# A change to a kernel

A Trainium2 kernel in Tile for eight cores. Each change is traced through the code before it is run; then its result is given, and at the end why.

## The inputs

From the reference program:

~~~python
D_MODEL = 1024
BATCH = 1
SEQ = 4096
DEPTH = 1
CHUNK = 64
N_MIXERS = 4
HEAD_DIM = 64
W_MIX = D_MODEL
N_HEADS = W_MIX // HEAD_DIM
N_KV_HEADS = 4
KV_W = N_KV_HEADS * HEAD_DIM
SWA_WINDOW = 128
SWA_PREV_CHUNKS = SWA_WINDOW // CHUNK - 1
CHUNK_PREV = 8
REL_CLIP = 128
CONV_WIDTH = 3
N_MEM = 256
MEM_HEADS = 4
MEM_HEAD_DIM = 128
MEM_W = MEM_HEADS * MEM_HEAD_DIM
BRANCH_W = W_MIX + MEM_W
DECAY_LORA = 64
ICLR_LORA = 64
RWKV_HEADS = N_HEADS
RWKV_HEAD_DIM = HEAD_DIM
GN_EPS = 64e-5
NORM_EPS = 1e-6
NEG_INF = -1e30
P_A = 3 * W_MIX
P_B = W_MIX + 2 * KV_W
P_C = 3 * W_MIX
P_D = 3 * W_MIX + DECAY_LORA + ICLR_LORA
P_MIX = (P_A, P_B, P_C, P_D)
kernel_name = 'interleaved_chunk_causal_hybrid_trunk'
_drawn_inputs = setup_float32
def setup_float32(seed: int = 0) -> dict:
    key = jax.random.key(0)
    ks = jax.random.split(key, 26)
    f32 = jnp.float32
    def nrm(k, shape, scale):
        return jax.random.normal(k, shape, f32) * scale
    n_a, n_b, n_c, n_d = _n_of(0), _n_of(1), _n_of(2), _n_of(3)
    extra = BRANCH_W + MEM_W
    return {
        'x': nrm(ks[0], (BATCH, SEQ, D_MODEL), 1.0),
        'mem': nrm(ks[1], (BATCH, N_MEM, D_MODEL), 1.0),
        'pre_norm': 1.0 + nrm(ks[2], (DEPTH, D_MODEL), 0.1),
        'post_norm': 1.0 + nrm(ks[3], (DEPTH, D_MODEL), 0.1),
        'mem_norm': 1.0 + nrm(ks[4], (DEPTH, D_MODEL), 0.1),
        'w_mem_kv': nrm(ks[5], (DEPTH, D_MODEL, 2 * MEM_W), D_MODEL ** -0.5),
        'w_out': nrm(ks[6], (DEPTH, BRANCH_W, D_MODEL), BRANCH_W ** -0.5),
        'w_in_a': nrm(ks[7], (n_a, D_MODEL, P_A + extra), D_MODEL ** -0.5),
        'conv_a': nrm(ks[8], (n_a, CONV_WIDTH, W_MIX), CONV_WIDTH ** -0.5),
        'w_in_b': nrm(ks[9], (n_b, D_MODEL, P_B + extra), D_MODEL ** -0.5),
        'sinks_b': nrm(ks[10], (n_b, N_HEADS), 1.0),
        'w_in_c': nrm(ks[11], (n_c, D_MODEL, P_C + extra), D_MODEL ** -0.5),
        'relbias_c': nrm(ks[12], (n_c, N_HEADS, 2 * REL_CLIP + 1), 0.5),
        'w_in_d': nrm(ks[13], (n_d, D_MODEL, P_D + extra), D_MODEL ** -0.5),
        'mu_d': jax.random.uniform(ks[14], (n_d, P_D), f32, 0.0, 1.0),
        'w0_d': jax.random.uniform(ks[15], (n_d, W_MIX), f32, -2.0, 4.0),
        'w2_d': nrm(ks[16], (n_d, DECAY_LORA, W_MIX), DECAY_LORA ** -0.5),
        'a0_d': nrm(ks[17], (n_d, W_MIX), 0.5),
        'a2_d': nrm(ks[18], (n_d, ICLR_LORA, W_MIX), ICLR_LORA ** -0.5),
        'kk_d': 0.85 + nrm(ks[19], (n_d, W_MIX), 0.1),
        'ka_d': 1.0 + nrm(ks[20], (n_d, W_MIX), 0.1),
        'rk_d': nrm(ks[21], (n_d, W_MIX), 0.1),
        'lnw_d': 1.0 + nrm(ks[22], (n_d, W_MIX), 0.1),
        'lnb_d': nrm(ks[23], (n_d, W_MIX), 0.02),
    }
def setup_float32(seed=0):
    import zlib
    import numpy as np
    out = dict(_drawn_inputs(seed))
    spreads = {}
    factors = {'mem_norm': 7.083}
    for name, (base, spread) in spreads.items():
        noise = np.random.default_rng([zlib.crc32(name.encode()), seed]).standard_normal(out[name].shape)
        drawn = base * np.exp(spread * noise) if base else spread * noise
        out[name] = __import__('jax').numpy.asarray(drawn.astype(out[name].dtype))
    for name, factor in factors.items():
        out[name] = (out[name] * factor).astype(out[name].dtype)
    return out
def setup_inputs():
    return {k: jnp.asarray(v).astype(jnp.bfloat16) for k, v in setup_float32(0).items()}
~~~

## The kernel

This version passes the check below.

~~~python
from contextlib import ExitStack
import numpy as np
import concourse.bass as bass
from concourse import mybir
from concourse.libnrt import PhysicalAddress, get_dma_mask_from_physical, logical_to_physical_core_id
from concourse.masks import make_identity
BF = mybir.dt.bfloat16
F32 = mybir.dt.float32
ACT = mybir.ActivationFunctionType
ALU = mybir.AluOpType
AX = mybir.AxisListType
ENG = mybir.EngineType
GROUPS = [list(range(8))]
def input_shard_spec():
    ranks = ("core_a", "core_b", "hbm")
    return {"x": (None, ranks, None), "w_mem_kv": (None, None, ranks)}
def route_to_rank0(arm):
    base = arm.logical - arm.logical % 8
    phys = [logical_to_physical_core_id(base + r, arm.node_id_4) for r in range(8)]
    masks = [get_dma_mask_from_physical(phys[r], phys[0]) for r in range(8)]
    rank = arm.logical % 8
    counts = [bin(m).count("1") for m in masks]
    return rank, PhysicalAddress.from_phys(phys[0], node_id=arm.node_id_4), masks[rank], counts
def kernel(tc, ins, outs):
    nc = tc.nc
    out = outs[0][0]
    x = ins["x"][0]
    D, NK, TC = 1024, 8, 256
    w_in = ins["w_in_a"][0].rearrange("(k p) n -> p k n", p=128)
    w_out = ins["w_out"][0].rearrange("(k p) n -> p k n", p=128)
    w_kv = ins["w_mem_kv"][0].rearrange("(k p) n -> p k n", p=128)
    OFF = {"b": 0, "c": 1024, "u": 2048, "g": 3072, "q": 4608}
    SCALE = 128.0 ** -0.5
    EPS = 1e-6
    table = np.zeros((8, 128, 10), np.float32)
    for r in range(8):
        if r:
            table[r, :, r - 1] = 1
        table[r, :, 8 if r < 4 else 9] = 1
    rank_table = nc.inline_tensor(table.reshape(1024, 10), name="rank_table")
    with (
        tc.tile_pool(name="const", bufs=1) as const,
        tc.tile_pool(name="weights", bufs=1) as wpool,
        tc.tile_pool(name="acts", bufs=1) as acts,
        tc.tile_pool(name="work", bufs=2) as work,
        tc.tile_pool(name="small", bufs=4) as small,
        tc.tile_pool(name="psum", bufs=8, space=bass.MemoryType.PSUM) as psp,
    ):
        def bank(name, dtype=F32):
            return psp.tile([128, 512 if dtype == F32 else 1024], dtype, tag="ps", name=name)
        eps = const.tile([128, 1], F32, name="eps")
        nc.vector.memset(eps[:], EPS)
        pre = const.tile([8, 128], BF, name="pre")
        root = const.tile([128, 1], F32, name="root")
        early = ExitStack()
        mpool = early.enter_context(tc.tile_pool(name="early", bufs=1))
        xt = [(mpool if t < 2 else acts).tile([128, D], BF, name=f"x{t}") for t in range(4)]
        xh = mpool.tile([2, D], BF, name="xh")
        prm = const.tile([32, 128], BF, name="prm")
        XCUT = 640
        for c in (slice(0, XCUT), slice(XCUT, D)):
            nc.sync.dma_start(out=xt[2][:, c], in_=x[256:384, c])
        nc.scalar.dma_start(out=xt[3][:], in_=x[384:512, :])
        nc.scalar.dma_start(out=pre[:], in_=ins["pre_norm"][0].rearrange("(k p) -> k p", p=128))
        nc.scalar.activation(root[:], eps[:], ACT.Sqrt)
        wt = {}
        def load_w(kind, j, load=nc.sync.dma_start):
            t = wpool.tile([128, NK, 256], BF, name=f"w_{kind}{j}")
            o = OFF[kind] + 256 * j
            load(out=t[:], in_=w_in[:, :, o : o + 256])
            wt[kind, j] = t
        def wblk(kind, i, k):
            return wt[kind, i // 2][:, k, (i % 2) * 128 : (i % 2) * 128 + 128]
        load_w("g", 0)
        nc.sync.dma_start(out=xh[:], in_=x[254:256, :])
        load_w("g", 1)
        nc.sync.dma_start(out=prm[0:8, :], in_=ins["mem_norm"][0].rearrange("(k p) -> k p", p=128))
        nc.sync.dma_start(out=prm[8:32, :], in_=ins["conv_a"][0].rearrange("j (k p) -> (j k) p", p=128))
        for kind in "cub":
            load_w(kind, 0)
        mraw = mpool.tile([128, 2, D], BF, name="mraw")
        nc.sync.dma_start(out=mraw[:], in_=ins["mem"][0].rearrange("(t p) d -> p t d", p=128))
        wkv = mpool.tile([128, NK, 128], BF, name="wkv")
        nc.sync.dma_start(out=wkv[:], in_=w_kv)
        pid = nc.sync.partition_id()
        sel = const.tile([128, 10], F32, name="sel")
        nc.sync.dma_start(out=sel[:], in_=rank_table[bass.ds(pid * 128, 128), :])
        for kind in "cub":
            load_w(kind, 1)
        nc.sync.dma_start(out=xt[0][:], in_=x[0:128, :])
        nc.sync.dma_start(out=xt[1][:], in_=x[128:256, :])
        for kind, j in (("g", 2), ("c", 2), ("u", 2), ("b", 2), ("q", 0), ("q", 1)):
            load_w(kind, j)
        wo = []
        gB = const.tile([128, D], BF, name="gB")
        gS = const.tile([128, 256], BF, name="gS")
        def late_loads(after):
            def load(**kw):
                tc.add_manual_dep(
                    nc.sync.dma_start(**kw).ins,
                    after.ins.name,
                    mybir.DependencyInfo(mybir.DependencyClass.Sync, mybir.DependencyReason.DATA),
                    reason="the exchange goes first through the DMA queues",
                )
            for kind, j in (("g", 3), ("c", 3), ("u", 3), ("b", 3), ("g", 4), ("g", 5)):
                load_w(kind, j, load)
            for k in range(3):
                t = wpool.tile([128, 4, D], BF, name=f"wo{k}")
                load(out=t[:], in_=w_out[:, 4 * k : 4 * k + 4, :])
                wo.append(t)
            load(out=gB[:], in_=ins["post_norm"][0].partition_broadcast(128))
            for q in range(4):
                load(out=gS[32 * q : 32 * q + 32, :], in_=ins["post_norm"][0][256 * q : 256 * q + 256].partition_broadcast(32))
        warm = mpool.tile([128, 512], BF, name="warm")
        nc.vector.memset(warm[:], 0.0)
        nhalf = const.tile([128, 1], F32, name="nhalf")
        nc.vector.memset(nhalf[:], -0.5)
        ident = const.tile([128, 128], BF, name="ident")
        make_identity(nc, ident[:])
        prmT = const.tile([128, 40], F32, name="prmT")
        pair_sum = const.tile([128, 64], F32, name="pair_sum")
        nc.gpsimd.tensor_add(pair_sum[:], ident[:, 0:64], ident[:, 64:128])
        piece_sum = const.tile([128, 32], F32, name="piece_sum")
        nc.gpsimd.tensor_add(piece_sum[:], pair_sum[:, 0:32], pair_sum[:, 32:64])
        def rsqrt_act(dst, ms, rows):
            sd = small.tile([128, 1], F32, name="sd")
            nc.scalar.activation(sd[:rows, :], ms, ACT.Sqrt)
            nc.vector.reciprocal(dst, sd[:rows, :])
        def rsqrt_pool(dst, ms, rows):
            me = small.tile([128, 1], F32, name="me")
            nc.gpsimd.tensor_scalar(me[:rows, :], ms, EPS, None, ALU.add)
            nc.gpsimd.tensor_tensor(dst, me[:rows, :], nhalf[:rows, :], ALU.pow)
        def scale_rows(xin, sd, rows):
            rs = small.tile([128, 1], F32, name="rs")
            nc.vector.reciprocal(rs[:rows, :], sd[:rows, :])
            xn = work.tile([128, D], BF, name="xn")
            for h in range(2):
                nc.vector.tensor_scalar_mul(xn[:rows, 512 * h : 512 * h + 512], xin[:, 512 * h : 512 * h + 512], rs[:rows, 0:1])
            return xn
        def root_mean_square(xin, rows, cut=0):
            junk = work.tile([128, D], BF, name="junk", bufs=1)
            ms = small.tile([128, 3], F32, name="ms3")
            sd = small.tile([128, 1], F32, name="sd")
            nc.scalar.activation(junk[:rows, cut:], xin[:, cut:], ACT.Square, scale=1.0 / 32.0, accum_out=ms[:rows, 0:1])
            bias = eps[:rows, 0:1]
            if cut:
                nc.vector.scalar_tensor_tensor(
                    junk[:rows, 0:cut], xin[:, 0:cut], 1.0 / 1024.0, xin[:, 0:cut], ALU.mult, ALU.mult, accum_out=ms[:rows, 1:2]
                )
                nc.vector.tensor_scalar_add(ms[:rows, 2:3], ms[:rows, 1:2], EPS)
                bias = ms[:rows, 2:3]
            nc.scalar.activation(sd[:rows, :], ms[:rows, 0:1], ACT.Sqrt, bias=bias)
            return sd
        def diagonal(sd):
            rs = small.tile([128, 1], F32, name="rs")
            nc.vector.reciprocal(rs[:], sd[:])
            dg = work.tile([128, 128], BF, name="dg")
            nc.vector.tensor_scalar_mul(dg[:], ident[:], rs[:, 0:1])
            return dg
        def norm_later(xin):
            junk = work.tile([128, D], BF, name="junk", bufs=1)
            ms = small.tile([128, 1], F32, name="ms")
            nc.scalar.activation(junk[:], xin, ACT.Square, scale=1.0 / 32.0, accum_out=ms[:])
            rs = small.tile([128, 1], F32, name="rs")
            rsqrt_pool(rs[:], ms[:], 128)
            xn = work.tile([128, D], BF, name="xn")
            nc.vector.tensor_scalar_mul(xn[:], xin, rs[:, 0:1])
            return xn
        def to_channels(xn, dst, rows, gcol):
            tp = bank("xT_ps", BF)
            tv = tp[:, 0 : NK * rows].rearrange("p (k r) -> p k r", k=NK)
            for k in range(NK):
                nc.tensor.transpose(tv[:, k, :], xn[:rows, k * 128 : (k + 1) * 128], ident[:rows, :rows])
            g = prmT[:, gcol : gcol + NK].unsqueeze(2).to_broadcast([128, NK, rows])
            nc.vector.tensor_tensor(dst, tv, g, ALU.mult)
        def scaled_to_channels(xin, dg):
            tps = [bank("xT_ps") for _ in range(2)]
            for k in range(NK):
                nc.tensor.matmul(tps[k // 4][:, k % 4 * 128 : k % 4 * 128 + 128], xin[:, k * 128 : k * 128 + 128], dg[:], start=True, stop=True)
            return tps
        def evacuate(tps, dst):
            g = prmT[:, 0:4].unsqueeze(2).to_broadcast([128, 4, 128])
            nc.vector.tensor_tensor(dst[:, 0:4, :], tps[0][:].rearrange("p (k r) -> p k r", k=4), g, ALU.mult)
            for k in range(4, NK):
                nc.scalar.activation(dst[:, k, :], tps[1][:, (k - 4) * 128 : (k - 3) * 128], ACT.Copy, scale=prmT[:, k : k + 1])
        def params(src, lo, n, halved=0):
            pt = bank("prmT_ps", BF)
            nc.tensor.transpose(pt[:, 0:n], src[:, :], ident[0:n, 0:n])
            nc.vector.tensor_copy(prmT[:, lo : lo + n - halved], pt[:, 0 : n - halved])
            if halved:
                nc.vector.tensor_scalar_mul(prmT[:, lo + n - halved : lo + n], pt[:, n - halved : n], 0.5)
        hT = [acts.tile([128, NK, TC + 2], BF, name="hTA", tag="hTA"), acts.tile([128, NK, TC], BF, name="hTB")]
        zlast = acts.tile([128, 8, 2], BF, name="zlast")
        zall = acts.tile([128, 8, 16], BF, name="zall")
        zhalo = acts.tile([128, 8, 2], BF, name="zhalo")
        kv_sb = acts.tile([128, 256], BF, name="kv_sb")
        kv_all = acts.tile([128, 8, 256], BF, name="kv_all")
        cur = [slice(2, 258), slice(None)]
        def proj(kind, i, ch, cols=slice(None), ps=None, off=0):
            h = hT[ch][:, :, cols]
            n = h.shape[2]
            if ps is None:
                ps = bank("pj")
            for k in range(NK):
                nc.tensor.matmul(ps[:, off : off + n], wblk(kind, i, k), h[:, k, :], start=k == 0, stop=k == NK - 1)
            return ps
        def silu2(g, roots_next=False):
            th = work.tile([128, TC], F32, name="th")
            nc.scalar.activation(th[:], g[:, :TC], ACT.Tanh, scale=0.5)
            if roots_next:
                nc.scalar.activation(root[:], th[:, 0:1], ACT.Sqrt, bias=eps[:, 0:1], scale=0.0)
            sg = work.tile([128, TC], BF, name="sg", bufs=6)
            nc.vector.scalar_tensor_tensor(sg[:], th[:], 1.0, g[:, :TC], ALU.add, ALU.mult)
            return sg
        def mix_block(i, ch, m, sg=None, gate_late=False):
            if sg is None and not gate_late:
                sg = silu2(proj("g", i, ch, cur[ch]))
                yield
            c = proj("c", i, ch)
            cs = work.tile([128, TC + 2], BF, name="cs")
            n = TC + 2 if ch == 0 else TC
            nc.scalar.copy(cs[:, :n], c[:, :n])
            yield
            u = proj("u", i, ch)
            z = work.tile([128, TC + 2], BF, name="z", bufs=3)
            nc.vector.tensor_mul(z[:, TC + 2 - n :], cs[:, :n], u[:, :n])
            if ch == 0:
                nc.vector.tensor_copy(zlast[:, i, :], z[:, TC : TC + 2])
            else:
                nc.vector.tensor_copy(z[:, 0:2], zhalo[:, i, :])
            t1 = work.tile([128, TC], BF, name="t1")
            nc.vector.tensor_scalar_mul(t1[:], z[:, 0:TC], prmT[:, 16 + i : 17 + i])
            t2 = work.tile([128, TC], BF, name="t2")
            nc.vector.scalar_tensor_tensor(t2[:], z[:, 1 : TC + 1], prmT[:, 24 + i : 25 + i], t1[:], ALU.mult, ALU.add)
            t3 = work.tile([128, TC], BF, name="t3")
            nc.vector.scalar_tensor_tensor(t3[:], z[:, 2 : TC + 2], prmT[:, 32 + i : 33 + i], t2[:], ALU.mult, ALU.add)
            if gate_late:
                yield
                sg = silu2(proj("g", i, ch, cur[ch]), roots_next=ch == 1)
            t5 = work.tile([128, TC], BF, name="t5")
            nc.vector.tensor_mul(t5[:], t3[:], sg[:])
            yield
            b = proj("b", i, ch, cur[ch])
            nc.vector.tensor_mul(m[:, i, :], t5[:], b[:, :TC])
            yield
        def queries(ch, qT):
            for hd in range(4):
                q = proj("q", hd, ch, cur[ch])
                nc.scalar.copy(qT[:, hd, :], q[:, :TC])
                yield
        def gates(ch, sgs):
            for hd in range(4):
                sgs.append(silu2(proj("g", 8 + hd, ch, cur[ch])))
                yield
        def run(stages, fillers=()):
            fillers = list(fillers)
            for stage in stages:
                for _ in stage:
                    if fillers:
                        fillers.pop(0)()
            for f in fillers:
                f()
        def attention(qT, pT, m, sgs):
            pns = {}
            def scores(t, pair):
                s = bank("s").rearrange("p (e c) -> p e c", e=2)
                for e in range(2):
                    hd = 2 * pair + e
                    nc.tensor.matmul(s[:, e, :], qT[:, hd, t * 128 : (t + 1) * 128], kv_all[:, hd, 0:256], start=True, stop=True)
                mx = small.tile([128, 2], F32, name="mx")
                nc.vector.reduce_max(mx[:], s, AX.X)
                nm = small.tile([128, 2], F32, name="nm")
                nc.vector.tensor_scalar_mul(nm[:], mx[:], -SCALE)
                p = work.tile([128, 2, 256], BF, name="p")
                sm = small.tile([128, 2], F32, name="sm")
                for e in range(2):
                    nc.scalar.activation(p[:, e, :], s[:, e, :], ACT.Exp, bias=nm[:, e : e + 1], scale=SCALE, accum_out=sm[:, e : e + 1])
                rc = small.tile([128, 2], F32, name="rc")
                nc.vector.reciprocal(rc[:], sm[:])
                pn = work.tile([128, 2, 256], BF, name="pn")
                for e in range(2):
                    nc.vector.tensor_scalar(pn[:, e, :], p[:, e, :], rc[:, e : e + 1], 0.5, ALU.mult, ALU.mult)
                pns[t, pair] = pn
            def transpose(t, pair):
                tp = bank("pT_ps", BF)
                pn = pns.pop((t, pair))
                for j in range(4):
                    nc.tensor.transpose(tp[:, j * 128 : (j + 1) * 128], pn[:, j // 2, (j % 2) * 128 : (j % 2) * 128 + 128], ident[:])
                nc.scalar.copy(pT[:, 4 * pair : 4 * pair + 4, t * 128 : (t + 1) * 128], tp[:, 0:512].rearrange("p (j c) -> p j c", j=4))
            def read(hd):
                o = bank("o")
                for mb in range(2):
                    nc.tensor.matmul(o[:, :TC], kv_all[:, 4 + hd, mb * 128 : (mb + 1) * 128], pT[:, 2 * hd + mb, :], start=mb == 0, stop=mb == 1)
                nc.vector.tensor_mul(m[:, 8 + hd, :], o[:, :TC], sgs[hd][:])
            def slot(*calls):
                def go():
                    for f, t, p in calls:
                        f(t, p)
                return go
            slots = [
                slot((scores, 0, 0)),
                slot(),
                slot((scores, 0, 1)),
                slot(),
                slot((transpose, 0, 0), (scores, 1, 0)),
                slot(),
                slot((transpose, 0, 1), (scores, 1, 1)),
                slot(),
                slot((transpose, 1, 0)),
                slot(),
                slot((transpose, 1, 1)),
                slot(),
            ]
            return slots + [lambda hd=hd: read(hd) for hd in range(4)]
        def out_tile(m, t, xr, korder, o):
            ys, ms2 = [], small.tile([128, 2], F32, name="ms2")
            for hf in range(2):
                y = bank("y")
                for n, k in enumerate(korder):
                    nc.tensor.matmul(y[:], m[:, k, t * 128 : (t + 1) * 128], wo[k // 4][:, k % 4, hf * 512 : (hf + 1) * 512], start=n == 0, stop=n == 11)
                junk = work.tile([128, D], BF, name="junk", bufs=1)
                nc.scalar.activation(junk[:, :512], y[:], ACT.Square, scale=1.0 / 32.0, accum_out=ms2[:, hf : hf + 1])
                ys.append(y)
            ms = small.tile([128, 1], F32, name="ms")
            nc.vector.tensor_add(ms[:], ms2[:, 0:1], ms2[:, 1:2])
            rs = small.tile([128, 1], F32, name="rs")
            rsqrt_pool(rs[:], ms[:], 128)
            for hf in range(2):
                sl = slice(hf * 512, (hf + 1) * 512)
                tm = work.tile([128, 512], BF, name="tm")
                nc.vector.scalar_tensor_tensor(tm[:], ys[hf][:], rs[:, 0:1], gB[:, sl], ALU.mult, ALU.mult)
                nc.vector.tensor_add(o[:, sl], tm[:], xr[:, sl])
        NSUB = 8
        def sub_matmuls(m, s, y, lo, hi, ks):
            for k in ks:
                for q in range(4):
                    nc.tensor.matmul(
                        y[32 * q : 32 * q + 32, 0 : hi - lo],
                        m[:, k, 32 * s : 32 * s + 32],
                        wo[k // 4][:, k % 4, q * 256 + lo : q * 256 + hi],
                        start=k == 8,
                        stop=k == 7,
                        tile_position=(0, 32 * q),
                    )
        def sub_squares(y, lo, hi, ms, yg):
            junk = work.tile([128, D], BF, name="junk", bufs=1)
            nc.scalar.activation(junk[:, : hi - lo], y[:, 0 : hi - lo], ACT.Square, scale=1.0 / 32.0, accum_out=ms)
            nc.vector.tensor_mul(yg[:, lo:hi], y[:, 0 : hi - lo], gS[:, lo:hi])
        def out_subs(m):
            prev = None
            def settle(prev):
                s, ms, yg = prev
                tot = bank("ms_ps")
                for j in range(ms.shape[1]):
                    for q in range(4):
                        nc.tensor.matmul(
                            tot[32 * q : 32 * q + 32, 0:1],
                            piece_sum[:],
                            ms[:, j : j + 1],
                            start=j == 0,
                            stop=j == ms.shape[1] - 1,
                            tile_position=(0, 32 * q),
                        )
                sd = small.tile([128, 1], F32, name="sd")
                nc.scalar.activation(sd[:], tot[:, 0:1], ACT.Sqrt, bias=eps[:, 0:1])
                rs = small.tile([128, 1], F32, name="rs")
                nc.vector.reciprocal(rs[:], sd[:])
                o = work.tile([128, 256], BF, name="osub", bufs=NSUB)
                nc.vector.scalar_tensor_tensor(o[:], yg[:], rs[:, 0:1], xs[:, s, :], ALU.mult, ALU.add)
                return s, o
            for s in range(NSUB):
                last = s == NSUB - 1
                spans = [(0, 192), (192, 256)] if last else [(0, 256)]
                cut = 9 if last else 8
                yg = work.tile([128, 256], BF, name="yg", bufs=3)
                ms = small.tile([128, len(spans)], F32, name=f"msub{len(spans)}")
                for j, (lo, hi) in enumerate(spans):
                    y = bank("y")
                    if j == 0 and prev is not None:
                        sub_matmuls(m, s, y, lo, hi, KORDER[:cut])
                        yield settle(prev)
                        sub_matmuls(m, s, y, lo, hi, KORDER[cut:])
                    else:
                        sub_matmuls(m, s, y, lo, hi, KORDER)
                    sub_squares(y, lo, hi, ms[:, j : j + 1], yg)
                prev = (s, ms, yg)
            yield settle(prev)
        KORDER = [8, 9, 10, 11] + list(range(8))
        out_r = out.rearrange("(r t p) d -> p r t d", r=8, p=128)
        out_t = out.rearrange("(r t) d -> t r d", r=8)
        out_q = out.rearrange("t (q d) -> q t d", q=4)
        subs = []
        def exchange(cc, t):
            rv = recv[t]
            for arm in tc.SwitchCoreId([ENG.Pool, ENG.SP], n=256):
                rank, dst, mask, counts = route_to_rank0(arm)
                if rank == 0:
                    cc.wait_entry_barrier(synchronizes=[rv[:, 1:8, :]])
                    cc.wait_inc(cc.sems[t], sum(counts[1:]), acquire=[rv[:, 1:8, :]])
                    nc.sync.dma_start(out=out_r[:, :, 2 + t, :], in_=rv[:])
                else:
                    cc.remote_dma(
                        rv[:, rank, :], rv[:, 0, :], remote_sem=cc.sems[t], pid=dst.pnc, routing_id=dst.rid, dma_engine_mask=mask
                    )
        def exchange_sub(cc, s, o):
            p0 = 32 * (s % 4)
            rv = recv[s // 4][p0 : p0 + 32, :, :]
            t0 = 32 * s
            split = NSUB - 1
            near, far = (cc.sems[s], cc.sems[s]) if s < split else (cc.sems[2 * s - split], cc.sems[2 * s - split + 1])
            sent = cc.sems[NSUB + 1]
            subs.append(o)
            for arm in tc.SwitchCoreId([ENG.Pool, ENG.SP], n=256):
                rank, dst, mask, counts = route_to_rank0(arm)
                if rank == 0:
                    cc.wait_entry_barrier(synchronizes=[rv])
                    nc.sync.dma_start(out=out_q[:, t0 : t0 + 32, :], in_=o[:])
                    for sem, lo, hi in [(near, 1, 8)] if s < split else [(near, 1, 4), (far, 4, 8)]:
                        cc.wait_inc(sem, sum(counts[lo:hi]), acquire=[rv[:, lo:hi, :]])
                        nc.sync.dma_start(out=out_t[t0 : t0 + 32, lo:hi, :], in_=rv[:, lo:hi, :])
                    continue
                sem = near if rank < 4 else far
                pieces = [
                    (
                        [bass.Src(o[32 * q : 32 * q + 32, :])],
                        [bass.Dst(rv[:, rank, q * 256 : q * 256 + 256], rid=dst.rid, pnc=dst.pnc, write_sem=sem.sem)],
                    )
                    for q in range(4)
                ]
                cc.remote_dma_fused([bass.RemoteDMATransfer(dma_engine_mask=mask, pieces=pieces)], local_sem=sent)
                if s == NSUB - 1:
                    cc.wait_inc(sent, NSUB * counts[rank], acquire_for_writing=[t[:] for t in subs], block_collective=True)
        with tc.manual_schedule(engines={ENG.Activation, ENG.DVE, ENG.PE}):
            wps = bank("warm_ps")
            for _ in range(9):
                nc.tensor.matmul(wps[:], warm[:, 0:128], warm[:], start=True, stop=True)
            sd2 = root_mean_square(xt[2][:], 128, XCUT)
            sd3 = root_mean_square(xt[3][:], 128, 512)
            dg2 = diagonal(sd2)
            params(pre, 0, 8)
            dg3 = diagonal(sd3)
            tps2 = scaled_to_channels(xt[2], dg2)
            tps3 = scaled_to_channels(xt[3], dg3)
            evacuate(tps2, hT[0][:, :, 2:130])
            evacuate(tps3, hT[0][:, :, 130:258])
            first = [bank("pj") for _ in range(2)]
            for i in range(2):
                proj("g", i, 0, slice(2, 130), first[i], 0)
            for i in range(2):
                proj("g", i, 0, slice(130, 258), first[i], 128)
            xnh = scale_rows(xh[:], root_mean_square(xh[:], 2), 2)
            g2 = proj("g", 2, 0, cur[0])
            params(prm, 8, 32, halved=24)
            to_channels(xnh, hT[0][:, :, 0:2], 2, 0)
            sgs0 = [silu2(first[0]), silu2(first[1]), silu2(g2)]
            sgs0.append(silu2(proj("g", 3, 0, cur[0])))
        m0 = acts.tile([128, 12, TC], BF, name="m", bufs=2)
        memT = mpool.tile([128, NK, 256], BF, name="memT")
        kvT = mpool.tile([128, 256], BF, name="kvT")
        kvk = mpool.tile([128, 256], BF, name="kvk")
        def mem_tile(t):
            to_channels(xnm[t], memT[:, :, t * 128 : (t + 1) * 128], 128, 8)
        def mem_proj():
            kps = bank("kv_ps")
            for k in range(NK):
                nc.tensor.matmul(kps[:, :256], wkv[:, k, :], memT[:, k, :], start=k == 0, stop=k == NK - 1)
            nc.scalar.copy(kvT[:], kps[:, :256])
        def mem_send():
            vps = bank("v_ps", BF)
            for mb in range(2):
                nc.tensor.transpose(vps[:, mb * 128 : (mb + 1) * 128], kvT[:, mb * 128 : (mb + 1) * 128], ident[:])
            nc.vector.tensor_scalar_mul(kvk[:], kvT[:], sel[:, 8:9])
            late_loads(nc.vector.scalar_tensor_tensor(kv_sb[:], vps[:, :256], sel[:, 9:10], kvk[:], ALU.mult, ALU.add))
        def nothing():
            pass
        xnm = [norm_later(mraw[:, t, :]) for t in range(2)]
        run(
            [mix_block(i, 0, m0, sgs0[i]) for i in range(4)],
            [nothing] * 5 + [lambda: mem_tile(0), lambda: mem_tile(1), nothing, nothing, mem_proj, mem_send],
        )
        xn0 = norm_later(xt[0][:])
        xn1 = norm_later(xt[1][:])
        early.close()
        late = ExitStack()
        lpool = late.enter_context(tc.tile_pool(name="late", bufs=1))
        recv = [lpool.tile([128, 8, D], BF, name=f"recv{t}") for t in range(2)]
        with tc.collective(replica_groups=GROUPS, shared_outs=[kv_all[:]], sems=1) as cc:
            inc = cc.remote_dma_broadcast_einops(kv_all[:], kv_sb[:], remote_sem=cc.sems[0], repeat="R p f -> S p R f")
            cc.wait_inc(cc.sems[0], inc, acquire=[kv_all[:]])
        q0 = acts.tile([128, 4, TC], BF, name="qT")
        run(
            [mix_block(4, 0, m0), queries(0, q0)],
            [nothing, lambda: to_channels(xn0, hT[1][:, :, 0:128], 128, 0), nothing, lambda: to_channels(xn1, hT[1][:, :, 128:256], 128, 0)],
        )
        sg8 = []
        pT0 = acts.tile([128, 8, TC], BF, name="pT")
        run([mix_block(5, 0, m0), mix_block(6, 0, m0), gates(0, sg8), mix_block(7, 0, m0, gate_late=True)], attention(q0, pT0, m0, sg8))
        with tc.collective(replica_groups=GROUPS, shared_outs=[zall[:]], sems=1, stream="halo") as cc:
            inc = cc.remote_dma_broadcast_einops(
                zall[:], zlast[:].rearrange("p i j -> p (i j)"), remote_sem=cc.sems[0], repeat="R p f -> S p R f"
            )
            cc.wait_inc(cc.sems[0], inc, acquire=[zall[:]])
        with tc.collective(replica_groups=GROUPS, shared_outs=[r[:, 1:8, :] for r in recv], sems=2, stream="first") as cc:
            for t in range(2):
                out_tile(m0, t, xt[2 + t], list(range(7)) + [8, 9, 10, 11, 7], recv[t][:, 0, :])
                exchange(cc, t)
        m1 = acts.tile([128, 12, TC], BF, name="m", bufs=2)
        q1 = acts.tile([128, 4, TC], BF, name="qT")
        run([queries(1, q1)])
        xs = acts.tile([128, NSUB, 256], BF, name="xs", tag="hTA")
        x_s = x.rearrange("(s p) (q d) -> q p s d", p=32, q=4)
        for q in range(4):
            nc.sync.dma_start(out=xs[32 * q : 32 * q + 32, :, :], in_=x_s[q][:, 0:NSUB, :])
        zsel = work.tile([128, 16, 8], F32, name="zsel", bufs=1)
        nc.vector.tensor_tensor(
            zsel[:], zall[:].rearrange("p r f -> p f r"), sel[:, 0:8].unsqueeze(1).to_broadcast([128, 16, 8]), ALU.mult
        )
        zsum = small.tile([128, 16], F32, name="zsum")
        nc.vector.reduce_sum(zsum[:], zsel[:], AX.X)
        nc.vector.tensor_copy(zhalo[:].rearrange("p i j -> p (i j)"), zsum[:])
        sg8 = []
        pT1 = acts.tile([128, 8, TC], BF, name="pT")
        run(
            [mix_block(0, 1, m1), mix_block(1, 1, m1), gates(1, sg8), mix_block(2, 1, m1)],
            attention(q1, pT1, m1, sg8),
        )
        run([mix_block(i, 1, m1, gate_late=i == 7) for i in range(3, 8)])
        with tc.collective(replica_groups=GROUPS, shared_outs=[r[:] for r in recv], sems=NSUB + 2, stream="second") as cc:
            for s, o in out_subs(m1):
                exchange_sub(cc, s, o)
        late.close()
~~~

## The check

Each version is built for the chip and then run in the instruction-level simulator with its race detector on. The run must end, and the outputs must be finite and agree with the reference within bounds. A version can fail by a data race, a semaphore race, a deadlock, NaN or inf, wrong values, a read of memory that it has not written, or a refusal by the build. The simulator fills memory that was never written with NaN and refuses most reads of bytes that still belong to an earlier tile. Tile gives a tile its slot at its first write; tiles of one tag take their slots in the order in which the code first writes them, while other ready work may be reordered; a deadlock over slots is found when the kernel is built.

## Change 1, to the kernel above

~~~diff
--- before.py
+++ after.py
@@ -58,9 +58,9 @@
         xh = mpool.tile([2, D], BF, name="xh")
         prm = const.tile([32, 128], BF, name="prm")
         XCUT = 640
-        for c in (slice(0, XCUT), slice(XCUT, D)):
-            nc.sync.dma_start(out=xt[2][:, c], in_=x[256:384, c])
-        nc.scalar.dma_start(out=xt[3][:], in_=x[384:512, :])
+        nc.sync.dma_start(out=xt[2][:, 0:XCUT], in_=x[256:384, 0:XCUT])
+        nc.scalar.dma_start(out=xt[2][:, XCUT:D], in_=x[256:384, XCUT:D])
+        nc.sync.dma_start(out=xt[3][:], in_=x[384:512, :])
         nc.scalar.dma_start(out=pre[:], in_=ins["pre_norm"][0].rearrange("(k p) -> k p", p=128))
         nc.scalar.activation(root[:], eps[:], ACT.Sqrt)
         wt = {}
@@ -122,10 +122,6 @@
         nc.gpsimd.tensor_add(pair_sum[:], ident[:, 0:64], ident[:, 64:128])
         piece_sum = const.tile([128, 32], F32, name="piece_sum")
         nc.gpsimd.tensor_add(piece_sum[:], pair_sum[:, 0:32], pair_sum[:, 32:64])
-        def rsqrt_act(dst, ms, rows):
-            sd = small.tile([128, 1], F32, name="sd")
-            nc.scalar.activation(sd[:rows, :], ms, ACT.Sqrt)
-            nc.vector.reciprocal(dst, sd[:rows, :])
         def rsqrt_pool(dst, ms, rows):
             me = small.tile([128, 1], F32, name="me")
             nc.gpsimd.tensor_scalar(me[:rows, :], ms, EPS, None, ALU.add)
@@ -144,6 +140,7 @@
             nc.scalar.activation(junk[:rows, cut:], xin[:, cut:], ACT.Square, scale=1.0 / 32.0, accum_out=ms[:rows, 0:1])
             bias = eps[:rows, 0:1]
             if cut:
+                junk = work.tile([128, XCUT], BF, name="junkv", bufs=1)
                 nc.vector.scalar_tensor_tensor(
                     junk[:rows, 0:cut], xin[:, 0:cut], 1.0 / 1024.0, xin[:, 0:cut], ALU.mult, ALU.mult, accum_out=ms[:rows, 1:2]
                 )
@@ -152,10 +149,8 @@
             nc.scalar.activation(sd[:rows, :], ms[:rows, 0:1], ACT.Sqrt, bias=bias)
             return sd
         def diagonal(sd):
-            rs = small.tile([128, 1], F32, name="rs")
-            nc.vector.reciprocal(rs[:], sd[:])
             dg = work.tile([128, 128], BF, name="dg")
-            nc.vector.tensor_scalar_mul(dg[:], ident[:], rs[:, 0:1])
+            nc.vector.tensor_scalar(dg[:], ident[:], sd[:, 0:1], None, ALU.divide)
             return dg
         def norm_later(xin):
             junk = work.tile([128, D], BF, name="junk", bufs=1)
@@ -181,7 +176,8 @@
         def evacuate(tps, dst):
             g = prmT[:, 0:4].unsqueeze(2).to_broadcast([128, 4, 128])
             nc.vector.tensor_tensor(dst[:, 0:4, :], tps[0][:].rearrange("p (k r) -> p k r", k=4), g, ALU.mult)
-            for k in range(4, NK):
+            nc.vector.tensor_scalar_mul(dst[:, 4, :], tps[1][:, 0:128], prmT[:, 4:5])
+            for k in range(5, NK):
                 nc.scalar.activation(dst[:, k, :], tps[1][:, (k - 4) * 128 : (k - 3) * 128], ACT.Copy, scale=prmT[:, k : k + 1])
         def params(src, lo, n, halved=0):
             pt = bank("prmT_ps", BF)
@@ -432,16 +428,15 @@
                     cc.wait_inc(sent, NSUB * counts[rank], acquire_for_writing=[t[:] for t in subs], block_collective=True)
         with tc.manual_schedule(engines={ENG.Activation, ENG.DVE, ENG.PE}):
             wps = bank("warm_ps")
-            for _ in range(9):
+            for _ in range(8):
                 nc.tensor.matmul(wps[:], warm[:, 0:128], warm[:], start=True, stop=True)
             sd2 = root_mean_square(xt[2][:], 128, XCUT)
-            sd3 = root_mean_square(xt[3][:], 128, 512)
             dg2 = diagonal(sd2)
+            sd3 = root_mean_square(xt[3][:], 128)
             params(pre, 0, 8)
-            dg3 = diagonal(sd3)
             tps2 = scaled_to_channels(xt[2], dg2)
-            tps3 = scaled_to_channels(xt[3], dg3)
             evacuate(tps2, hT[0][:, :, 2:130])
+            tps3 = scaled_to_channels(xt[3], diagonal(sd3))
             evacuate(tps3, hT[0][:, :, 130:258])
             first = [bank("pj") for _ in range(2)]
             for i in range(2):
~~~

### Trace

1. Diff, hunk by hunk.
 - Loads: `xt[2][:, XCUT:D]` moves to the scalar queue and `xt[3]` to sync.
 - `rsqrt_act` is deleted.
 - `root_mean_square`: the VectorE square writes a new work tile, tag `junkv`, [128, 640] BF, bufs=1.
 - `diagonal`: the reciprocal and its `rs` tile go; a `tensor_scalar` with `ALU.divide` by `sd[:, 0:1]` writes `dg`.
 - `evacuate`: channel 4 moves from ScalarE to VectorE, so `tps[1]` has two reading engines.
 - Manual schedule: 8 warm matmuls; `sd3` without a cut; `diagonal(sd3)` after `evacuate(tps2, ...)`.

2. Loads. Does every byte of `xt[2]` and `xt[3]` still arrive? Columns 0:640 come by sync and 640:1024 by scalar, which together make 1024; `xt[3]` has all of `x[384:512, :]`. The readers of `xt[2]` are the ScalarE square of 640:1024, the VectorE square of 0:640, the `scaled_to_channels` matmuls, and much later `out_tile`. Two queues do not order completion between them, but Tile tracks each write to the tile and puts its own semaphore wait before each read. Both are plain bf16 copies into SBUF, which either hardware queue can carry. ScalarE does not wait for data when it issues them, so no cycle starts here.

3. `rsqrt_act`. The printed callers use `rsqrt_pool` only: `norm_later` and `out_tile`. No call is left dangling. The tag `sd` survives through `root_mean_square` and `settle`.

4. `junkv`. For `sd2`, cut=640: ScalarE writes `junk[:, 640:]` (384 columns), then the name is rebound and VectorE writes `junkv[:, 0:640]`, exactly its width. `ms[:, 0:1]` comes from ScalarE, `ms[:, 1:2]` from VectorE, and `ms[:, 2:3]` from the add. The Sqrt reads columns 0 and 2, both written. For `sd3` and `xh`, cut=0: the square covers 0:1024 into column 0, and `bias = eps[:rows, 0:1]`. Columns 1 and 2 are unwritten but also unread. The sum of squares over 1024 with scale 1/32 is the mean, as before.

5. Space: is there room for 1280 more bytes per partition? Sum, each tile rounded up to 32 bytes:
 - const: eps 32, pre 256, root 32, prm 256, sel 64, gB 2048, gS 512, nhalf 32, ident 256, prmT 160, pair_sum 256, piece_sum 128 = 4032.
 - weights: 20 tiles of 4096 = 81920, plus three `wo` of 8192 = 24576; 106496.
 - acts: x2, x3 4096; hTA 4128 (shared with `xs`); hTB 4096; zlast, zall, zhalo 320; kv_sb 512; kv_all 4096; m 12288; qT 2048; pT 4096 = 35680.
 - work: xn 4096, junk 2048, junkv 1280, dg 512, th 2048, sg 3072, cs 1088, z 1632, t1/t2/t3/t5 4096, p 2048, pn 2048, tm 2048, osub 4096, yg 1536, zsel 512 = 32160.
 - small: 12 tags of 32 and zsum 64, four slots: 1792.
 - early: x0, x1 4096, xh 2048, mraw 4096, wkv 2048, warm 1024, memT 4096, kvT and kvk 1024 = 18432; late: two `recv` of 16384 = 32768. `early.close()` precedes late, so 32768 counts.
 The total is 212928. The Trainium skill gives 224 KiB less 16 KiB of descriptor scratch, about 208 KiB = 212992. It fits with 64 bytes to spare. The limit is stated as approximate, and any reservation by the builder for its own constants is not printed, so this stays a live risk without a line that shows an overflow.

6. `diagonal`. Is the new operation sound? `ident` is bf16 0/1 and `sd` an fp32 [128, 1] pointer scalar; both lie in SBUF at partition 0. The Vector page lists DIVIDE among its hardware ALU operations, computes in fp32 and reads a pointer scalar in its own dtype. `sd` is sqrt(mean + 1e-6), above zero, so off-diagonals are 0 and diagonals 1/sd, rounded to bf16 once as before. `sd` is ScalarE output read by VectorE; Tile orders that pair. Operand order is in0 over scalar, which is the wanted quotient.

7. `evacuate`. Can VectorE and ScalarE collide on `tps[1]`? VectorE reads columns 0:128, ScalarE 128:512 of the same bank and all quadrants. By the Trainium skill's PSUM page even two reads from different engines in one bank and quadrant collide. Tile serializes any same-bank pair of two engines within a tensor, so the ScalarE copies for k = 5, 6, 7 wait for the VectorE read. Coverage: 0..3 from `tps[0]`, 4 by `prmT[:, 4:5]`, 5..7 by `range(5, NK)`; all eight are written, with the right gain. Destination slices are disjoint.

8. Manual order: does any engine wait in a ring?
 - VectorE: square and add for `sd2`, dg2, prmT copy, evacuate tps2 (two operations), dg3, evacuate tps3.
 - ScalarE: Square and Sqrt for `sd2`, Square and Sqrt for `sd3`, three copies of tps2, three of tps3.
 - TensorE: 8 warm, transpose of `pre`, tps2, tps3, `pj`.
 dg3 waits behind the evacuation, which needs the tps2 matmuls, earlier on TensorE and needing dg2. tps3 needs dg3. Every edge points backwards in program order, so there is no ring. `prmT[:, 0:8]` is written before evacuation reads it.

9. Slots. PSUM: warm 1, prmT 1, tps2 2, tps3 2, `pj` 2, which makes 8; the ninth, g2, takes warm's slot, whose matmuls have finished being needed. `dg` holds two of two. `sd` has four slots for sd2, sd3 and the halo. `junk` has one, used successively by the ScalarE squares. The warm result is read by nobody, so 8 or 9 matmuls changes no value.

10. Weighing. No printed line leaves a race, an unwritten read or a wrong value. The riskiest new access is the shared read of `tps[1]`, closed by Tile's same-bank serialization. The residual doubt is the 64-byte margin of step 5: if the builder keeps more than that, the build refuses for space. On the printed figures it fits, so a pass is expected.

Verdict before the run: it passes the check (chance of passing: 70 in 100).

### Result

The version was refused by the build.

~~~text
ValueError: Not enough space for pool "late" with 32 kb per partition, max_allocated=0 in MemoryType.SB. There was 31.90625 kb per partition left
Pool allocated at kernel.py:574
~~~

## Trying a fix

The message says that the `late` pool needs 32 KiB per partition, the two `recv` tiles of 8 × 1024 bf16, 32768 bytes, and that 31.90625 KiB, 32672 bytes, are left: 96 short. Step 5 counted 32832 left, 160 more; the message does not say what holds those bytes. Of the change's lines only the `junkv` tile adds space: 640 bf16, 1280 bytes, in `work`, which stays open to the end. Without it 33952 would be left. A repair has to keep at least 96 bytes out of the pools that live beside `late`. Every call of `root_mean_square` comes before `early.close()`, so `mpool` can hold the scratch and return it before `recv`. VectorE keeps its own tile, with no new wait on a shared tag.

~~~diff
--- before.py
+++ after.py
@@ -141,5 +141,5 @@
             bias = eps[:rows, 0:1]
             if cut:
-                junk = work.tile([128, XCUT], BF, name="junkv", bufs=1)
+                junk = mpool.tile([128, XCUT], BF, name="junkv")
                 nc.vector.scalar_tensor_tensor(
                     junk[:rows, 0:cut], xin[:, 0:cut], 1.0 / 1024.0, xin[:, 0:cut], ALU.mult, ALU.mult, accum_out=ms[:rows, 1:2]
~~~

With `junkv` in `early`, 33952 bytes are left for `late`, which needs 32768: 1184 to spare. `early` grows from 18432 to 19712 bytes, well under what `late` takes in the same place. The tile is written once, by the square for `sd2`, and Tile orders any later use of its bytes. What remains is what the refused build hid, chiefly the `ALU.divide` in `diagonal` and the new manual order; steps 6 to 9 show no fault there. Chance of passing: 88 in 100.

The patched version stopped with an error in the simulator.

~~~text
concourse.bass_interp.WorkerFailure: Worker process crashed during simulation: 1 (exit code 1), 2 (exit code 1), 3 (exit code 1), 4 (exit code 1), 5 (exit code 1), 7 (exit code 1), 8 (exit code 1)
Worker 1 raised NotImplementedError: DVE TensorScalarPtr wait:S[Pool_88]>=2 out=[dt.bfloat16@dg_213_set:[[128, 128], [1, 128]]] in=[dt.bfloat16@ident_177_set:[[128, 128], [1, 128]], dt.float32@sd_207_set:[[1, 128], [1, 1]]] op0=AluOpType.divide reverse0=False op1=AluOpType.bypass reverse1=False apply_transpose=False is_tensor_scalar_addr=False is_scalar_tensor_tensor=False is_tensor_tensor_scan=False negate_second_output=False  update:S[DVE_88]++1 layer=timed_kernel: divide has no VectorE implementation on trn2 (neuron-cc rejects it); use GpSimd
(The other workers' errors are in this exception's `raised`, and on stderr.)
~~~

### A second try, on top of the first

The first patch held: the build no longer refuses `late`, and the simulator now reaches a second fault that the refusal hid. Worker 1 stops at a VectorE instruction with output `dg`, inputs `ident` and the fp32 `sd`, and `op0=AluOpType.divide`; the text says that divide has no VectorE implementation on trn2. The change set this off in `diagonal`, where `nc.vector.tensor_scalar(..., ALU.divide)` replaced a reciprocal and a multiply. Step 6 inferred support from the datapath's divide stages, which serve the Reciprocal instruction. No other printed line uses `ALU.divide`. A repair can form 1/`sd` with operations that VectorE has. GpSimd, which the message offers, would move the work out of the manual VectorE order, so `reciprocal` and `tensor_scalar_mul` come back here; every other part of the change stays.

~~~diff
--- before.py
+++ after.py
@@ -151,5 +151,7 @@
         def diagonal(sd):
             dg = work.tile([128, 128], BF, name="dg")
-            nc.vector.tensor_scalar(dg[:], ident[:], sd[:, 0:1], None, ALU.divide)
+            rs = small.tile([128, 1], F32, name="rs")
+            nc.vector.reciprocal(rs[:], sd[:])
+            nc.vector.tensor_scalar_mul(dg[:], ident[:], rs[:, 0:1])
             return dg
         def norm_later(xin):
~~~

Both operations stand in the version that passed, with the same operands and dtypes, and `scale_rows` still uses the pair. The tag `rs` already has its four slots in `small`, so the space total does not grow and 1184 bytes stay spare. On VectorE each reciprocal waits only for its own Sqrt, which needs nothing later in the order, so no ring arises. The new `evacuate` split and queue choice have not yet been run to the end; they are the remaining risk. Chance of passing: 93 in 100.

The patched version passed the check.

The run confirms the space repair and the VectorE operations together: the patch cures both faults for the check, and the new load queues, the `evacuate` split and the manual order pass with it. No run tested any of these hunks alone, and the patched version was not run on a chip. Given up is the single-operation `diagonal`; no other printed line needs mending.

## Why change 1 failed

The rule for the space, from the message, is that a pool must fit in what is left beside the pools still open. `work` stays open to the end, so its `junkv` counts when `late` opens, although it is used only in the manual schedule. Before the change the VectorE square wrote columns 0 to `cut` of the same `junk` tile as ScalarE, so no such bytes existed.

The rule for the second fault, from the simulator's message, is that `divide` has no VectorE implementation on trn2. The earlier `reciprocal` and `tensor_scalar_mul` protected `diagonal`.

On a chip. The build refuses this version, so no program exists and nothing reaches a chip.

The trace in hindsight. Step 5 went wrong. Its sum recounts correctly: 180160 bytes outside `early` and `late`, 212928 with `late`. It then closed on "It fits with 64 bytes to spare", measured against a limit that the SBUF page of the Trainium skill gives only as about 208 KiB. The message implies that, against 212992, 160 bytes more were taken than the printed tiles account for. What holds them is not printed.

The step noted the possible reservation, yet the forecast rested on the fit. The printed code showed the direction: a 1280-byte buffer, used once, in a pool that lives through the peak, leaving a 64-byte margin.

Step 6 also went wrong, as the first try's run showed. It took `DIVIDE`, a datapath operation that the Vector page lists for `Reciprocal`, as leave for `tensor_scalar` to use `ALU.divide`. Step 10 then named only the space as a residual doubt, so the second fault had no share in the estimate. The patched version puts the reciprocal back; this takes no space, since the tag `rs` of `small` is there in any case.

To carry over. When a change adds a scratch tile to a pool that stays open while a large later pool is allocated, add up the bytes at that later peak. Treat a margin of tens of bytes against an approximate limit as a likely refusal. A datapath that serves one instruction does not show that another instruction may take the same operation.
